# Two stacks of attention, convolution, Fourier-mixing and feed-forward layers

A Trainium2 kernel in raw Bass, and a series of changes to it. Each change is traced through the code, then its result is given.

The kernel runs two iterations of `layer1` and then two of `layer2` over an activation `x` that stays in SBUF. SP streams weight chunks into the three slots of `raw`; the Scalar engine copies each chunk to `hi`, the Vector engine writes the remainder to `lo`, and the Tensor engine forms each weight product from the three matmuls of `mm3`. The eight PSUM banks are reused for projections, scores, transposes and statistics, and the Scalar and Vector engines empty them. Each engine has its own program, and only semaphores order the engines; a `Count` object in each program turns the running totals, loop registers included, into wait values. The per-layer parameters are copied from `prm_all` into one shared buffer `prm` at the start of every layer.

## The inputs

The reference program's inputs, by name, type and shape:

~~~text
x: float32 [1, 256, 1024]
ffn1_norm: float32 [2, 1024]
ffn1_w_up: float32 [2, 1024, 5632]
ffn1_w_down: float32 [2, 2816, 1024]
mix_norm: float32 [2, 1024]
w_in: float32 [2, 1024, 8704]
b_in: float32 [2, 8704]
q_norm: float32 [2, 3, 64]
k_norm: float32 [2, 3, 64]
w_attn_proj: float32 [2, 512, 1024]
conv_w: float32 [2, 31, 1024]
conv_b: float32 [2, 1024]
conv_ln_g: float32 [2, 1024]
conv_ln_b: float32 [2, 1024]
w_conv_proj: float32 [2, 1024, 1024]
b_conv_proj: float32 [2, 1024]
w_out: float32 [2, 1024, 1024]
ffn2_norm: float32 [2, 1024]
ffn2_w_up: float32 [2, 1024, 5632]
ffn2_w_down: float32 [2, 2816, 1024]
final_norm: float32 [2, 1024]
norm1_2: float32 [2, 1024]
w_in_2: float32 [2, 1024, 1280]
w_fourier_2: float32 [2, 512, 512]
b_fourier_2: float32 [2, 512]
q_norm_2: float32 [2, 64]
k_norm_2: float32 [2, 64]
sink_2: float32 [2, 8]
g_fourier_out_2: float32 [2, 512]
g_attn_out_2: float32 [2, 512]
w_o_2: float32 [2, 1024, 1024]
norm2_2: float32 [2, 1024]
w_up_2: float32 [2, 1024, 5632]
conv_w_2: float32 [2, 3, 5632]
conv_b_2: float32 [2, 5632]
w_down_2: float32 [2, 2816, 1024]
~~~

## The kernel

This version passes the check below. Parts that the changes do not touch are left out, as marked.

~~~python
import math
import numpy as np
import concourse.bass as bass
from concourse import mybir
F32 = mybir.dt.float32
F32R = mybir.dt.float32r
ALU = mybir.AluOpType
ACT = mybir.ActivationFunctionType
AX = mybir.AxisListType
P = 128
D = 1024
S = 256
KT = D // P
L = 2
DFF = 2816
JT = DFF // P
PAIRS = JT // 2
HD = 64
HEADS = 8
GROUPS = 3
TAPS = 31
HALF = TAPS // 2
EPS = 1e-6
NEG = -1e30
SLOTS = 3
CW = 16 * P
UPW = 2 * HALF + S
OUT_BANKS = (6, 0, 1, 2)
FFN_CHUNKS = JT + PAIRS
GLU0 = FFN_CHUNKS
QK0 = GLU0 + 8
V0 = QK0 + 12
GATE0 = V0 + 6
PROJ0 = GATE0 + 8
WOUT0 = PROJ0 + 12
FFN2_0 = WOUT0 + 8
CHUNKS1 = FFN2_0 + FFN_CHUNKS
B_Q0 = 0
B_K = 2
B_V = 3
B_U0 = 4
B_DFT0 = 6
B_SEQ = 8
B_WF = 9
# ... lines 45 to 49 left out
def _columns(table, spec):
    at = 0
    for name, n in spec:
        table[name] = at
        at += n
    return at
# ... lines 56 to 58 left out
NP2 = _columns(P2, [("norm1", 8), ("q_g", 1), ("k_g", 1), ("sink", 8), ("four_b", 4), ("four_g", 4),
                    ("attn_g", 4), ("norm2", 8), ("conv", JT * 8)])
C = {}
NCONST = _columns(C, [("ident", P), ("ones", P), ("heads", P), ("rot", P), ("cos1", S), ("sin1", S),
                      ("cos2", S), ("sin2", S), ("eps", 1), ("mask1", 4 * S), ("mask2", 2 * S)])
def half_chunk_1(c):
    return PROJ0 <= c < FFN2_0
def half_chunk_2(c):
    return c in (B_K, B_V, B_SEQ) or B_WO0 <= c < B_FFN0
class Count:
    def __init__(self, start):
        self.n = dict(start)
        self.loops = []
        self.followed = set()
    def at(self, name, ahead=0):
        v = self.n.get(name, 0) + ahead
        for reg, per in self.loops:
            if per.get(name, 0):
                v = reg * per[name] + v
        return v
    def up(self, name, k=1):
        self.n[name] = self.n.get(name, 0) + k
        self.followed.add(name)
        return self.at(name)
    def enter(self, reg, per):
        self.loops.append((reg, per))
        before = dict(self.n), self.followed
        self.followed = set()
        return before
    def leave(self, before, times):
        _, per = self.loops.pop()
        before, outer = before
        wrong = {k: (self.n[k] - before.get(k, 0), per.get(k, 0)) for k in self.followed
                 if self.n[k] - before.get(k, 0) not in (0, per.get(k, 0))}
        assert not wrong, wrong
        self.followed = outer
        for k, v in per.items():
            self.n[k] = before.get(k, 0) + v * times
_FFN_LOOP = dict(hi=3, lo=3, pe=3, slot=3, load0=16, load1=16, load2=16, half=1, silu=2, prod=2, hidhi=2,
                 hid=2)
PER_FFN1 = dict(_FFN_LOOP)
PER_FFN2 = dict(_FFN_LOOP, up=2, conv3=2, link=4)
def _stream(chunks):
    return dict(hi=chunks, lo=chunks, pe=chunks, slot=chunks, load0=16 * chunks // 3,
                load1=16 * chunks // 3, load2=16 * chunks // 3)
def _ffns(n):
    return dict(half=n * PAIRS, silu=2 * n * PAIRS, prod=2 * n * PAIRS, hidhi=2 * n * PAIRS,
                hid=2 * n * PAIRS, zero=n)
PER_LAYER1 = dict(
    _stream(CHUNKS1), **_ffns(2), x=16, sq=16, stat=4, std=4, h32=12, hhi=12, h=12, prm=1,
    bv=16, sig=8, u=8, z=12, zsq=12, qstat=12, qstd=12, qn=12, rot=12, qk=12, v=3, gate=9,
    s=16, nm=16, p=16, pt=16, ptc=16, o=8, y=8, yt=1, ythi=2, yth=2,
    conv=8, mu=1, cc=8, csq=4, cvar=1, cstd=1, cn=4, cs=4, cshi=4, csh=4, mix=4, mixhi=4, mixh=4,
    link=4 + KT * (TAPS - 1) + 2 * 12 + 16 + 8 + 1 + 4)
PER_LAYER2 = dict(
    _stream(CHUNKS2), **_ffns(1), x=8, sq=8, stat=2, std=2, h32=8, hhi=8, h=8, prm=1,
    z=3, zsq=3, qstat=3, qstd=3, qn=3, rot=3, qk=3, v=1, s=16, nm=16, p=16, pt=16, ptc=16, o=8, y=8,
    es=8, uhi=2, uh=2, ghi=4, g=4, fhi=2, f=2, yf=2, fsq=2, fstat=1, fstd=1, ysum=1, ystd=1, yn=1, mf=2,
    ya=2, yt=1, mixhi=4, mixh=4, up=JT, conv3=JT, link=2 + 1 + 2 * 3 + 16 + 16 + 1 + 1 + 1 + 2 * JT)
class Semaphores:
    NAMES = ("const", "maskld", "setup", "xld", "bv", "hi", "lo", "pe", "x", "sq", "stat", "std", "h32", "hhi", "h",
             "prm", "zero", "silu", "prod", "hidhi", "hid", "half", "sig", "u", "z", "zsq", "qstat",
             "qstd", "qn", "rot", "qk", "v", "gate", "s", "nm", "p", "pt", "ptc", "o", "y", "yt",
             "ythi", "yth", "conv", "mu", "cc", "csq", "cvar", "cstd", "cn", "cs", "cshi", "csh",
             "mix", "mixhi", "mixh", "link", "out", "nat", "up", "conv3", "es", "uhi", "uh", "ghi", "g",
             "fhi", "f", "yf", "fsq", "fstat", "fstd", "ysum", "ystd", "yn", "mf", "ya")
def build(nc, d):
    sem = {n: nc.alloc_semaphore("s_" + n) for n in Semaphores.NAMES}
    load = [nc.alloc_semaphore(f"s_load{i}") for i in range(SLOTS)]
    state = {"at": -(-nc.sbuf_base // 64) * 64}
    def sb(name, shape, dt, at=None):
        size = int(np.prod(shape[1:])) * 4
        if at is None:
            at = state["at"]
            state["at"] += -(-size // 64) * 64
        return nc.alloc_sbuf_tensor_at(name, shape, dt, offset=at)
    raw = sb("raw", [P, SLOTS, CW], F32)
    hi = sb("hi", [P, SLOTS, CW], F32R)
    lo = sb("lo", [P, SLOTS, CW], F32R)
    x = sb("x", [P, KT, S], F32)
    h_hi = sb("h_hi", [P, KT, S], F32R)
    h_lo = sb("h_lo", [P, KT, S], F32R)
    sq = sb("sq", [P, KT, S], F32)
    const = sb("const", [P, C["mask1"]], F32)
# ... lines 143 to 150 left out
    small = sb("small", [P, 96], F32)
    at_a = state["at"]
    qk = sb("qk", [P, 24, S], F32)
    s_hi = sb("s_hi", [P, KT, S], F32R, at_a)
    s_lo = sb("s_lo", [P, KT, S], F32R, at_a + KT * S * 4)
    at_v = state["at"]
    v_sb = sb("v", [P, 2, GROUPS * 512], F32)
    hid_hi = sb("hid_hi", [P, 2, S], F32R, at_v)
    hid_lo = sb("hid_lo", [P, 2, S], F32R, at_v + 2048)
    silu_t = sb("silu_t", [P, 2, S], F32, at_v + 4096)
    prod_t = sb("prod_t", [P, 2, S], F32, at_v + 6144)
    at_u = state["at"]
    upad = sb("upad", [P, KT, UPW], F32)
    yt_hi = sb("yt_hi", [P, 4, S], F32R, at_u)
# ... lines 165 to 167 left out
    bv = sb("bv", [P, GROUPS * 512], F32, at_u + (KT * UPW + KT * S) * 4)
    at_t = state["at"]
    z = sb("z", [P, 2, S], F32)
    zsq = sb("zsq", [P, 2, S], F32)
    qn = sb("qn", [P, 2, 2, S], F32)
    y_sb = sb("y_sb", [P, 2, 512], F32, state["at"])
    t1 = sb("t1", [P, 2, S], F32)
    t2 = sb("t2", [P, 2, S], F32)
    p_sb = sb("p_sb", [P, 2, 2 * S], F32, at_t)
    pt_sb = sb("pt_sb", [P, 2, 4, P], F32, at_t + 4096)
    sgm = sb("sgm", [P, 2, S], F32, at_t)
    f_hi = sb("f_hi", [P, 4, S], F32R, at_a)
    f_lo = sb("f_lo", [P, 4, S], F32R, at_a + 4096)
    qk2 = sb("qk2", [P, 5, S], F32, at_a + 8192)
    v2 = sb("v2", [P, 2, P], F32, at_a + 14336)
    ub = sb("ub", [P, 2, 2, S + 2], F32, at_a)
    c3 = sb("c3", [P, 2, 2, S], F32, at_a + 6144)
    g_hi = sb("g_hi", [P, 2, 2, 512], F32R, at_u)
    g_lo = sb("g_lo", [P, 2, 2, 512], F32R, at_u + 8192)
    yf = sb("yf", [P, 4, S], F32, at_u + 16384)
    ysq = sb("ysq", [P, 4, S], F32, at_u + 20480)
    ya = sb("ya", [P, 4, S], F32, at_u + 24576)
    assert at_u + 28672 <= at_t
    bank = [nc.alloc_psum_tensor(f"bank{i}", [P, 512], F32) for i in range(8)]
    ident = const[:, C["ident"]:C["ident"] + P]
    ones = const[:, C["ones"]:C["ones"] + P]
    heads = const[:, C["heads"]:C["heads"] + P]
    rot = const[:, C["rot"]:C["rot"] + P]
    nmx, den, rden, mx, nsink, esink = (small[:, 16 * i:16 * i + 16] for i in range(6))
    def col(table, name, i=0):
        return prm[:, table[name] + i:table[name] + i + 1]
    def two(t):
        return t.rearrange("p (j s) -> p j s", j=2)
    def natural(t):
        return t.rearrange("p (i e) -> p e i", e=2)
    def evens_first(t):
        return t.rearrange("p (e i) -> p e i", e=2)
    def sp_program(sp):
        cnt = Count({})
        def chunk(c, src, half):
            sp.wait_ge(sem["lo"], cnt.up("lo"))
            w = CW // 2 if half else CW
            sp.dma_start(raw[:, c % SLOTS, 0:w], src[:, 0:w]).then_inc(load[c % SLOTS], 16)
        def ffn_stream(layer_reg, stream, cb, chunks):
            with sp.Fori(0, PAIRS) as i:
                before = cnt.enter(i, dict(lo=3))
                for k in range(3):
                    chunk(cb + k, stream[layer_reg * chunks + (i * 3 + (cb + k))], False)
                cnt.leave(before, PAIRS)
        with sp.Fori(0, L) as l:
            layer = cnt.enter(l, dict(lo=CHUNKS1))
            ffn_stream(l, d["w1"], 0, CHUNKS1)
            sp.dma_start(bv[:, :], d["bv"][l]).then_inc(sem["bv"], 16)
# ... lines 221 to 224 left out
        with sp.Fori(0, L) as l:
            layer = cnt.enter(l, dict(lo=CHUNKS2))
            for c in range(B_FFN0):
                chunk(c, d["w2"][l * CHUNKS2 + c], half_chunk_2(c))
# ... lines 229 to 232 left out
    def pe_program(pe):
        cnt = Count(dict(lo=SLOTS))
        mm = nc.tensor.matmul
        def mm3(out, w_hi, w_lo, a_hi, a_lo, start=False):
            mm(out, w_hi, a_hi, start=start, stop=False, skip_group_check=True)
            mm(out, w_hi, a_lo, start=False, stop=False, skip_group_check=True)
            return mm(out, w_lo, a_hi, start=False, stop=True, skip_group_check=True)
        def take(name, k=1):
            pe.wait_ge(sem[name], cnt.up(name, k))
        def tile(part, c, i, n=P):
            return part[:, c % SLOTS, i * P:i * P + n]
        def pairs(c, out, k0, nk, a_hi, a_lo, start, ready=None):
            take("lo")
            for k in range(nk):
                if ready and k % 2 == 0:
                    take(ready)
                for j in range(2):
                    last = mm3(out[:, j * S:(j + 1) * S], tile(hi, c, 2 * k + j), tile(lo, c, 2 * k + j),
                               a_hi[:, k0 + k, :], a_lo[:, k0 + k, :], start=start and k == 0 and j == 0)
            last.then_inc(sem["pe"], 1)
        def norm_stat():
            for p in range(4):
                take("sq")
                for j in range(2):
                    last = mm(bank[7][:, 0:S], ones, sq[:, 2 * p + j, :], start=(p + j == 0), stop=(p == 3 and j == 1))
            last.then_inc(sem["stat"], 1)
        def down(c):
            take("lo")
            for k in range(2):
                take("hid")
                for m in range(KT):
                    last = mm3(bank[2 + m // 2][:, (m % 2) * S:(m % 2 + 1) * S], tile(hi, c, 8 * k + m),
                               tile(lo, c, 8 * k + m), hid_hi[:, k, :], hid_lo[:, k, :])
                last.then_inc(sem["half" if k == 0 else "pe"], 1)
        def ffn(cb, per, free):
            norm_stat()
            pairs(cb, bank[0], 0, KT, h_hi, h_lo, True, ready="h")
            take("zero")
            pairs(cb + 1, bank[1], 0, KT, h_hi, h_lo, True)
            with pe.Fori(0, PAIRS - 1) as i:
                before = cnt.enter(i, per)
                take(free)
                pairs(cb + 2, bank[0], 0, KT, h_hi, h_lo, True)
                down(cb + 3)
                take(free)
                pairs(cb + 4, bank[1], 0, KT, h_hi, h_lo, True)
                cnt.leave(before, PAIRS - 1)
            down(cb + FFN_CHUNKS - 1)
            cnt.up(free, 2)
        def qk_tail(i, n, width=2 * S):
            w = [2 * S] * (n - 1) + [width]
            if 1 <= i <= n:
                take("zsq")
                if i >= 2:
                    pe.wait_ge(sem["qstd"], cnt.at("qstd", i - 1))
                wi = w[i - 1]
                mm(bank[7][:, 0:wi], heads, zsq[:, 0:wi // S, :], start=True, stop=True).then_inc(sem["qstat"], 1)
            if i >= 2:
                take("qn")
                if i >= 3:
                    pe.wait_ge(sem["qk"], cnt.at("qk", i - 2))
                wi = w[i - 2]
                mm(bank[6][:, 0:wi], rot, qn[:, i % 2, 0:wi // S, :], start=True, stop=True).then_inc(sem["rot"], 1)
        def score(h, groups, mask=mask_r):
            for qt in range(2):
                if h >= 1:
                    pe.wait_ge(sem["p"], cnt.at("p", 2 * h - 1 + qt))
                width = sum(g[-1] for g in groups)
                mm(bank[2 + qt][:, 0:width], ident_r[:, :], mask[:, qt, 0:width], start=True, stop=False,
                   skip_group_check=True)
                at = 0
                for q, k, r, n in groups:
                    cols = slice(0, S) if n == S else slice(qt * P, (qt + 1) * P)
                    last = mm(bank[2 + qt][:, at:at + n], q[r:r + HD, qt * P:(qt + 1) * P], k[r:r + HD, cols],
                              start=False, stop=True, skip_group_check=True)
                    at += n
                last.then_inc(sem["s"], 1)
# ... lines 310 to 328 left out
        def heads_done():
            cnt.up("p", 16)
            cnt.up("nm", 16)
            take("ptc", 16)
            take("y", 8)
        def y_transposes():
            for ft in range(4):
                for qt in range(2):
                    last = nc.tensor.transpose(
                        bank[4 + ft // 2][:, (ft % 2) * S + qt * P:(ft % 2) * S + (qt + 1) * P],
                        y_sb[:, qt, ft * P:(ft + 1) * P], ident)
            last.then_inc(sem["yt"], 1)
        def groups1(h):
            r = HD * (h % 2)
            return [(qk[:, 4 * g + h // 2, :], qk[:, 12 + 4 * g + h // 2, :], r, S if g == 0 else P)
                    for g in range(GROUPS)]
        def values1(h):
            def vs(qt):
                def v(g, kt):
                    return v_sb[:, kt, g * 512 + h * HD:g * 512 + (h + 1) * HD]
                return [v(0, 0), v(0, 1), v(1, qt), v(2, qt)]
            return vs
        def layer1():
# ... lines 352 to 410 left out
            for p in range(4):
                c = PROJ0 + 3 * p
                if p >= 2:
                    pe.wait_ge(sem["mix"], cnt.at("mix", p - 1))
                pairs(c, bank[2 * (p % 2)], 0, 4, yt_hi, yt_lo, True)
                for e in range(2):
                    pairs(c + 1 + e, bank[2 * (p % 2) + 1], 4 * e, 4, s_hi, s_lo, e == 0, ready="csh" if p == 0 else None)
            cnt.up("mix", 4)
            for m in range(KT):
                project(WOUT0 + m, m, "mixh" if m == 0 else None)
            ffn(FFN2_0, PER_FFN1, "prod")
            norm_stat()
        def project(c, m, ready):
            take("lo")
            for k in range(KT):
                if ready and k % 2 == 0:
                    take(ready)
                last = mm3(bank[OUT_BANKS[m // 2]][:, (m % 2) * S:(m % 2 + 1) * S], tile(hi, c, k), tile(lo, c, k),
                           h_hi[:, k, :], h_lo[:, k, :], start=(m % 2 == 0 and k == 0))
            last.then_inc(sem["pe"], 1)
        def layer2():
            norm_stat()
            pairs(B_Q0, bank[0], 0, KT, h_hi, h_lo, True, ready="h")
            pairs(B_Q0 + 1, bank[1], 0, KT, h_hi, h_lo, True)
            qk_tail(1, 3, S)
            take("lo")
            for k in range(KT):
                last = mm3(bank[2][:, 0:S], tile(hi, B_K, k), tile(lo, B_K, k), h_hi[:, k, :], h_lo[:, k, :],
                           start=(k == 0))
            last.then_inc(sem["pe"], 1)
            qk_tail(2, 3, S)
            take("lo")
            for k in range(KT):
                for st in range(2):
                    a_hi, a_lo = (t[:, k, st * P:(st + 1) * P] for t in (h_hi, h_lo))
                    last = mm3(bank[3][:, st * P:(st + 1) * P], a_hi, a_lo, tile(hi, B_V, k), tile(lo, B_V, k),
                               start=(k + st == 0))
            last.then_inc(sem["pe"], 1)
            qk_tail(3, 3, S)
            pairs(B_U0, bank[4], 0, KT, h_hi, h_lo, True)
            qk_tail(4, 3, S)
            pairs(B_U0 + 1, bank[5], 0, KT, h_hi, h_lo, True)
            cnt.up("qstd", 3)
            take("qk", 3)
            take("z", 3)
            take("v")
            score(0, groups2(0), mask2_r)
            for t in range(8):
                if t < 4 and t % 2 == 0:
                    dft(t // 2)
                elif t == 4:
                    sequence_dft()
                elif t == 6:
                    fourier_project()
                transposes(t, 2)
                if t < 7:
                    score(t + 1, groups2(t + 1), mask2_r)
                values(t, values2(t))
            heads_done()
            for p in range(2):
                take("fsq")
                for j in range(2):
                    last = mm(bank[7][:, 0:S], ones, ysq[:, 2 * p + j, :], start=(p + j == 0), stop=(p + j == 2))
            last.then_inc(sem["fstat"], 1)
            take("yn")
            y_transposes()
            for m in range(KT):
                project(B_WO0 + m, m, "mixh" if m == 0 else None)
            ffn(B_FFN0, PER_FFN2, "up")
        def groups2(h):
            return [(qk2[:, h % 4, :], qk2[:, 4, :], HD * (h // 4), S)]
        def values2(h):
            return lambda qt: [v2[:, kt, HD * (h // 4):HD * (h // 4 + 1)] for kt in range(2)]
# ... lines 484 to 521 left out
    def act_program(act):
        cnt = Count(dict(pe=SLOTS))
        fn = nc.scalar.activation
        def take(name, k=1):
            act.wait_ge(sem[name], cnt.up(name, k))
        def split(c, half=False):
            s = c % SLOTS
            w = CW // 2 if half else CW
            act.wait_ge(load[s], cnt.up(f"load{s}", 16))
            act.wait_ge(sem["pe"], cnt.up("slot"))
            fn(hi[:, s, 0:w], raw[:, s, 0:w], ACT.Copy).then_inc(sem["hi"], 1)
        def norm(h_too=True):
            for p in range(4):
                take("x")
                fn(sq[:, 2 * p:2 * p + 2, :], x[:, 2 * p:2 * p + 2, :], ACT.Square).then_inc(sem["sq"], 1)
            take("stat")
            fn(std[:, 0, :], bank[7][:, 0:S], ACT.Sqrt, scale=1.0 / D, bias=eps[:, 0:1]).then_inc(sem["std"], 1)
            if h_too:
                for p in range(4):
                    take("h32")
                    fn(h_hi[:, 2 * p:2 * p + 2, :], sq[:, 2 * p:2 * p + 2, :], ACT.Copy).then_inc(sem["hhi"], 1)
        def up(u):
            take("pe")
            fn(silu_t[:, u, :], bank[u][:, 0:S], ACT.Silu).then_inc(sem["silu"], 1)
        def hidden(u):
            take("prod")
            fn(hid_hi[:, u, :], prod_t[:, u, :], ACT.Copy).then_inc(sem["hidhi"], 1)
        def ffn1(cb):
            norm()
            split(cb + 2)
            up(0)
            split(cb + 3)
            hidden(0)
            up(1)
            hidden(1)
            with act.Fori(0, PAIRS - 1) as i:
                before = cnt.enter(i, PER_FFN1)
                split(cb + 4)
                up(0)
                split(cb + 5)
                take("half")
                hidden(0)
                take("pe")
                split(cb + 6)
                up(1)
                hidden(1)
                cnt.leave(before, PAIRS - 1)
            split(cb + FFN_CHUNKS + 1)
            take("half")
            take("pe")
# ... lines 572 to 594 left out
        def exps(h, width):
            for qt in range(2):
                take("nm")
                i = 2 * h + qt
                fn(p_sb[:, qt, 0:width], bank[2 + qt][:, 0:width], ACT.Exp, scale=HD ** -0.5,
                   bias=nmx[:, i:i + 1], accum_out=den[:, i:i + 1]).then_inc(sem["p"], 1)
# ... lines 601 to 607 left out
        def layer1():
# ... lines 609 to 642 left out
            for b in range(2):
                fn(yt_hi[:, 2 * b:2 * b + 2, :], two(bank[4 + b][:, :]), ACT.Copy).then_inc(sem["ythi"], 1)
            take("gate", 8)
            fn(gate[:, :, :], gate[:, :, :], ACT.Sigmoid).then_inc(sem["gate"], 1)
# ... lines 647 to 661 left out
            for p in range(4):
# ... lines 663 to 666 left out
                take("mix")
                fn(h_hi[:, 2 * p:2 * p + 2, :], sq[:, 2 * p:2 * p + 2, :], ACT.Copy).then_inc(sem["mixhi"], 1)
            for m in range(KT):
                split(WOUT0 + m + 2, half_chunk_1(WOUT0 + m + 2))
# ... lines 671 to 673 left out
        def up2(u):
            take("pe")
            fn(ub[:, u, :, 1:S + 1], two(bank[u][:, :]), ACT.Copy).then_inc(sem["up"], 1)
        def silu2(u):
            take("conv3")
            fn(silu_t[:, u, :], c3[:, u, 0, :], ACT.Silu).then_inc(sem["silu"], 1)
        def ffn2(cb):
            norm()
            split(cb + 2)
            up2(0)
            split(cb + 3)
            silu2(0)
            hidden(0)
            up2(1)
            silu2(1)
            hidden(1)
            with act.Fori(0, PAIRS - 1) as i:
                before = cnt.enter(i, PER_FFN2)
                split(cb + 4)
                up2(0)
                split(cb + 5)
                silu2(0)
                take("half")
                hidden(0)
                take("pe")
                split(cb + 6)
                up2(1)
                silu2(1)
                hidden(1)
                cnt.leave(before, PAIRS - 1)
            split(cb + FFN_CHUNKS + 1)
            take("half")
            take("pe")
        def high_part(out, full, name):
            return fn(out, full, ACT.Copy).then_inc(sem[name], 1)
        def layer2():
# ... lines 710 to 756 left out
            for b in range(2):
                take("mf")
                high_part(h_hi[:, 2 * b:2 * b + 2, :], yf[:, 2 * b:2 * b + 2, :], "mixhi")
            take("yt")
            for b in range(2):
                for j in range(2):
                    last = fn(ya[:, 2 * b + j, :], bank[4 + b][:, j * S:(j + 1) * S], ACT.Identity,
                              scale=col(P2, "attn_g", 2 * b + j))
                last.then_inc(sem["ya"], 1)
            for b in range(2):
                take("ya")
                high_part(h_hi[:, 4 + 2 * b:6 + 2 * b, :], ya[:, 2 * b:2 * b + 2, :], "mixhi")
            for m in range(KT):
                split(B_WO0 + m + 2, half_chunk_2(B_WO0 + m + 2))
# ... lines 771 to 775 left out
            .then_inc(sem["const"], 16)
        act.dma_start(prm_all[:, :], d["prm"]).then_inc(sem["const"], 16)
        act.wait_ge(sem["setup"], 1)
        split(0)
        split(1)
        with act.Fori(0, L) as l:
            before = cnt.enter(l, PER_LAYER1)
            layer1()
            cnt.leave(before, L)
        act.wait_ge(sem["nat"], 1)
        with act.Fori(0, L) as l:
            before = cnt.enter(l, PER_LAYER2)
            layer2()
            cnt.leave(before, L)
    def dve_program(v):
        cnt = Count(dict(pe=SLOTS, x=4))
        start = {}
        def take(name, k=1):
            v.wait_ge(sem[name], cnt.up(name, k))
        def pe_after(c):
            return start["pe"] + (c + 1)
        def link(ins):
            ins.then_inc(sem["link"], 1)
            v.wait_ge(sem["link"], cnt.up("link"))
        def split(c, half=False):
            s = c % SLOTS
            w = CW // 2 if half else CW
            take("hi")
            v.tensor_tensor(lo[:, s, 0:w], raw[:, s, 0:w], hi[:, s, 0:w].bitcast(F32), ALU.subtract)\
                .then_inc(sem["lo"], 1)
        def low_part(out, full, high, name):
            return v.tensor_tensor(out, full, high.bitcast(F32), ALU.subtract).then_inc(sem[name], 1)
        def norm(table, gain, final=False):
            take("std")
            link(v.reciprocal(rstd[:, :], std[:, 0, :]))
            for p in range(4):
                for j in range(2):
                    t = 2 * p + j
                    last = v.scalar_tensor_tensor((x if final else sq)[:, t, :], x[:, t, :], col(table, gain, t),
                                                  rstd[:, :], ALU.mult, ALU.mult)
                last.then_inc(sem["x" if final else "h32"], 1)
            if not final:
                for p in range(4):
                    take("hhi")
                    low_part(h_lo[:, 2 * p:2 * p + 2, :], sq[:, 2 * p:2 * p + 2, :], h_hi[:, 2 * p:2 * p + 2, :], "h")
        def product(u):
            take("silu")
            v.tensor_tensor(prod_t[:, u, :], silu_t[:, u, :], bank[u][:, S:2 * S], ALU.mult).then_inc(sem["prod"], 1)
        def hidden(u):
            take("hidhi")
            low_part(hid_lo[:, u, :], prod_t[:, u, :], hid_hi[:, u, :], "hid")
        def clear_banks():
            for b in range(4):
                last = v.memset(bank[2 + b][:, :], 0.0)
            last.then_inc(sem["zero"], 1)
        def add_to_x(banks, factor):
            for p, b in enumerate(banks):
                v.scalar_tensor_tensor(x[:, 2 * p:2 * p + 2, :], two(bank[b][:, :]), factor,
                                       x[:, 2 * p:2 * p + 2, :], ALU.mult, ALU.add).then_inc(sem["x"], 1)
        def ffn1(cb, gain):
            norm(P1, gain)
            clear_banks()
            split(cb + 2)
            product(0)
            split(cb + 3)
            hidden(0)
            product(1)
            hidden(1)
            with v.Fori(0, PAIRS - 1) as i:
                before = cnt.enter(i, PER_FFN1)
                split(cb + 4)
                product(0)
                split(cb + 5)
                hidden(0)
                split(cb + 6)
                product(1)
                hidden(1)
                cnt.leave(before, PAIRS - 1)
            split(cb + FFN_CHUNKS + 1)
            v.wait_ge(sem["pe"], pe_after(cb + FFN_CHUNKS - 1))
            add_to_x(range(2, 6), 0.5)
# ... lines 857 to 884 left out
        def head_out(h, sink=False):
            take("o")
            i = 2 * h
            if sink:
                take("es")
                link(v.tensor_tensor(den[:, i:i + 2], den[:, i:i + 2], esink[:, i:i + 2], ALU.add))
            link(v.reciprocal(rden[:, i:i + 2], den[:, i:i + 2]))
            for qt in range(2):
                last = v.tensor_scalar(y_sb[:, qt, h * HD:(h + 1) * HD], bank[6 + h % 2][:, qt * HD:(qt + 1) * HD],
                                       rden[:, i + qt:i + qt + 1], None, ALU.mult)
            last.then_inc(sem["y"], 1)
        def conv_taps():
            for q in range(4):
                before = [None, None]
                for k in range(TAPS):
                    for j in range(2):
                        t = 2 * q + j
                        src = upad[:, t, k:k + S]
                        w = col(P1, "conv_w", t * TAPS + k)
                        if k == 0:
                            ins = v.tensor_scalar(cv[:, t, :], src, w, col(P1, "conv_b", t), ALU.mult, ALU.add)
                        else:
                            v.wait_ge(sem["link"], before[j])
                            ins = v.scalar_tensor_tensor(cv[:, t, :], src, w, cv[:, t, :], ALU.mult, ALU.add)
                        if k < TAPS - 1:
                            ins.then_inc(sem["link"], 1)
                            before[j] = cnt.up("link")
                        else:
                            ins.then_inc(sem["conv"], 1)
                        yield
        def layer1(l):
            start["pe"] = cnt.at("pe")
            v.wait_ge(sem["x"], cnt.at("x"))
            v.tensor_copy(prm[:, 0:NP1], prm_all[:, bass.ds(l * NP1, NP1)]).then_inc(sem["prm"], 1)
            take("prm")
            ffn1(0, "ffn1")
            norm(P1, "mix")
            v.memset(upad[:, :, 0:HALF], 0.0)
            v.memset(upad[:, :, HALF + S:UPW], 0.0)
            for t in range(8):
                c = GLU0 + t
                split(c + 2)
                take("sig")
                v.scalar_tensor_tensor(natural(upad[:, t, HALF:HALF + S]), evens_first(bank[c % 3][:, 0:S]),
                                       col(P1, "glu_b", t), evens_first(sgm[:, t % 2, :]), ALU.add, ALU.mult)\
                    .then_inc(sem["u"], 1)
            take("u", 8)
            conv = conv_taps()
            def some_taps(n):
                for _ in range(n):
                    next(conv, None)
            c1, s1 = const[:, C["cos1"]:C["cos1"] + S], const[:, C["sin1"]:C["sin1"] + S]
            def qk_at(i):
                qk_step(i, 12, qk, lambda i: col(P1, "qk_g", i // 2), c1, s1)
# ... lines 939 to 965 left out
            for b in range(2):
                take("ythi")
                low_part(yt_lo[:, 2 * b:2 * b + 2, :], two(bank[4 + b][:, :]), yt_hi[:, 2 * b:2 * b + 2, :], "yth")
            take("mu")
            for t in range(KT):
                v.scalar_tensor_tensor(evens_first(sq[:, t, :]), natural(bank[0][:, 0:S]), -1.0 / D,
                                       natural(cv[:, t, :]), ALU.mult, ALU.add).then_inc(sem["cc"], 1)
            take("cstd")
            link(v.reciprocal(rstd[:, :], std[:, 0, :]))
            for p in range(4):
                for j in range(2):
# ... lines 977 to 982 left out
            for p in range(4):
                for k in range(3):
                    split(PROJ0 + 3 * p + k + 2, True)
                v.wait_ge(sem["pe"], pe_after(PROJ0 + 3 * p + 2))
                a, b = bank[2 * (p % 2)], bank[2 * (p % 2) + 1]
                v.tensor_tensor(t1[:, :, :], two(a[:, :]), gate[:, 2 * p:2 * p + 2, :], ALU.mult)
                for j in range(2):
                    last = v.scalar_tensor_tensor(t2[:, j, :], b[:, j * S:(j + 1) * S], col(P1, "proj_b", 2 * p + j),
                                                  gate[:, 8 + 2 * p + j, :], ALU.add, ALU.mult)
                link(last)
                v.tensor_tensor(sq[:, 2 * p:2 * p + 2, :], t1[:, :, :], t2[:, :, :], ALU.add).then_inc(sem["mix"], 1)
                take("mixhi")
                low_part(h_lo[:, 2 * p:2 * p + 2, :], sq[:, 2 * p:2 * p + 2, :], h_hi[:, 2 * p:2 * p + 2, :], "mixh")
            for m in range(KT):
                split(WOUT0 + m + 2, half_chunk_1(WOUT0 + m + 2))
                if m % 2:
                    v.wait_ge(sem["pe"], pe_after(WOUT0 + m))
                    p = m // 2
                    v.scalar_tensor_tensor(x[:, 2 * p:2 * p + 2, :], two(bank[OUT_BANKS[p]][:, :]), 1.0,
                                           x[:, 2 * p:2 * p + 2, :], ALU.mult, ALU.add).then_inc(sem["x"], 1)
            ffn1(FFN2_0, "ffn2")
            norm(P1, "final", final=True)
        def conv3(u, at):
            take("up")
            for e in range(2):
                last = v.tensor_scalar(c3[:, u, e, :], ub[:, u, e, 0:S], at(4 * e), at(4 * e + 3), ALU.mult, ALU.add)
            link(last)
            for e in range(2):
                last = v.scalar_tensor_tensor(c3[:, u, e, :], ub[:, u, e, 1:S + 1], at(4 * e + 1), c3[:, u, e, :],
                                              ALU.mult, ALU.add)
            link(last)
            for e in range(2):
                last = v.scalar_tensor_tensor(c3[:, u, e, :], ub[:, u, e, 2:S + 2], at(4 * e + 2), c3[:, u, e, :],
                                              ALU.mult, ALU.add)
            last.then_inc(sem["conv3"], 1)
        def product2(u):
            take("silu")
            v.tensor_tensor(prod_t[:, u, :], silu_t[:, u, :], c3[:, u, 1, :], ALU.mult).then_inc(sem["prod"], 1)
        def ffn2(cb):
            norm(P2, "norm2")
            clear_banks()
            v.memset(ub[:, :, :, 0:1], 0.0)
            link(v.memset(ub[:, :, :, S + 1:S + 2], 0.0))
            split(cb + 2)
            conv3(0, lambda q: col(P2, "conv", q))
            split(cb + 3)
            product2(0)
            hidden(0)
            conv3(1, lambda q: col(P2, "conv", 8 + q))
            product2(1)
            hidden(1)
            with v.Fori(0, PAIRS - 1) as i:
                before = cnt.enter(i, PER_FFN2)
                def at(u):
                    return lambda q: prm[:, bass.ds(i * 16 + (P2["conv"] + 16 + 8 * u + q), 1)]
                split(cb + 4)
                conv3(0, at(0))
                split(cb + 5)
                product2(0)
                hidden(0)
                split(cb + 6)
                conv3(1, at(1))
                product2(1)
                hidden(1)
                cnt.leave(before, PAIRS - 1)
            split(cb + FFN_CHUNKS + 1)
            v.wait_ge(sem["pe"], pe_after(cb + FFN_CHUNKS - 1))
            add_to_x(range(2, 6), 1.0)
        def layer2(l):
            start["pe"] = cnt.at("pe")
            v.wait_ge(sem["x"], cnt.at("x"))
            v.tensor_copy(prm[:, 0:NP2], prm_all[:, bass.ds(l * NP2 + L * NP1, NP2)]).then_inc(sem["prm"], 1)
            take("prm")
            link(v.tensor_scalar(nsink[:, 0:HEADS], prm[:, P2["sink"]:P2["sink"] + HEADS], -1.0, None, ALU.mult))
            norm(P2, "norm1")
            c2, s2 = const[:, C["cos2"]:C["cos2"] + S], const[:, C["sin2"]:C["sin2"] + S]
            for i in range(6):
                split(i + 2, half_chunk_2(i + 2))
                if i < 5:
                    qk_step(i, 3, qk2, lambda i: col(P2, "k_g" if i == 2 else "q_g"), c2, s2, S)
                if i == 3:
                    v.wait_ge(sem["pe"], pe_after(B_V))
                    v.tensor_copy(v2[:, :, :].rearrange("p a b -> p (a b)"), bank[3][:, 0:S]).then_inc(sem["v"], 1)
                if i >= 4:
                    p = i - 4
                    take("uhi")
                    low_part(f_lo[:, 2 * p:2 * p + 2, :], two(bank[i][:, :]), f_hi[:, 2 * p:2 * p + 2, :], "uh")
            for t in range(8):
                row_max(t, S, nsink[:, t:t + 1])
                if t:
                    head_out(t - 1, True)
                if t % 2 == 0:
                    c = B_DFT0 + t // 2
                    split(c + 2, half_chunk_2(c + 2))
                    for b in range(2):
                        if t < 4:
                            take("ghi")
                            low_part(g_lo[:, b, t // 2, :], bank[b][:, :], g_hi[:, b, t // 2, :], "g")
                        elif t == 4:
                            take("fhi")
                            low_part(f_lo[:, 2 * b:2 * b + 2, :], two(bank[b][:, :]), f_hi[:, 2 * b:2 * b + 2, :], "f")
            head_out(7, True)
            take("ystd")
            link(v.reciprocal(small[:, 94:96], small[:, 92:94]))
            for qt in range(2):
                last = v.tensor_scalar(y_sb[:, qt, :], y_sb[:, qt, :], small[:, 94 + qt:95 + qt], None, ALU.mult)
            last.then_inc(sem["yn"], 1)
            take("fstd")
            link(v.reciprocal(rstd[:, :], std[:, 0, :]))
            for b in range(2):
                for j in range(2):
                    t = 2 * b + j
                    last = v.scalar_tensor_tensor(yf[:, t, :], yf[:, t, :], col(P2, "four_g", t), rstd[:, :],
                                                  ALU.mult, ALU.mult)
                last.then_inc(sem["mf"], 1)
            for b in range(4):
                take("mixhi")
                src = yf if b < 2 else ya
                low_part(h_lo[:, 2 * b:2 * b + 2, :], src[:, 2 * (b % 2):2 * (b % 2) + 2, :],
                         h_hi[:, 2 * b:2 * b + 2, :], "mixh")
            for m in range(KT):
                split(B_WO0 + m + 2, half_chunk_2(B_WO0 + m + 2))
                if m % 2:
                    v.wait_ge(sem["pe"], pe_after(B_WO0 + m))
                    p = m // 2
                    v.scalar_tensor_tensor(x[:, 2 * p:2 * p + 2, :], two(bank[OUT_BANKS[p]][:, :]), 1.0,
                                           x[:, 2 * p:2 * p + 2, :], ALU.mult, ALU.add).then_inc(sem["x"], 1)
            ffn2(B_FFN0)
        v.wait_ge(sem["const"], 48)
        v.tensor_copy(ident_r[:, :], ident)
        stage = cv[:, :, :].rearrange("p t s -> p (t s)")
        v.tensor_copy(mask_r[:, :, :].rearrange("p a b -> p (a b)"), stage[:, 0:4 * S])
        v.tensor_copy(mask2_r[:, :, :].rearrange("p a b -> p (a b)"), stage[:, 4 * S:6 * S]).then_inc(sem["setup"], 1)
        v.wait_ge(sem["xld"], 16)
        v.sem_inc(sem["lo"], SLOTS)
        v.sem_inc(sem["x"], 4)
        split(0)
        split(1)
        with v.Fori(0, L) as l:
            before = cnt.enter(l, PER_LAYER1)
            layer1(l)
            cnt.leave(before, L)
        v.wait_ge(sem["x"], 4 + L * PER_LAYER1["x"])
        for t in range(KT):
            last = v.tensor_copy(natural(sq[:, t, :]), evens_first(x[:, t, :]))
        link(last)
        v.tensor_copy(x[:, :, :], sq[:, :, :]).then_inc(sem["nat"], 1)
        v.wait_ge(sem["nat"], 1)
# ... lines 1131 to 1136 left out
        def _(sp):
            sp_program(sp)
            sp.wait_ge(sem["x"], 4 + L * (PER_LAYER1["x"] + PER_LAYER2["x"]))
            sp.dma_start(d["out"], x[:, :, :]).then_inc(sem["out"], 16)
            sp.wait_ge(sem["out"], 16)
        @block.tensor
        def _(pe):
            pe_program(pe)
        @block.scalar
        def _(act):
            act_program(act)
        @block.vector
        def _(v):
            dve_program(v)
def _tiles(w, rows, cols):
    return w.reshape(rows, P, cols, P).transpose(0, 2, 1, 3)
def _chunk(tiles):
    a = np.concatenate(tiles, axis=1)
    return np.pad(a, ((0, 0), (0, CW - a.shape[1])))
def _pair_chunks(w, tile_pairs, k0=0, nk=None):
    t = _tiles(w, w.shape[0] // P, w.shape[1] // P)
    nk = nk or t.shape[0]
    return [_chunk([t[k, j] for k in range(k0, k0 + nk) for j in pair]) for pair in tile_pairs]
# ... lines 1160 to 1167 left out
def _feature_major(v):
    return v.reshape(-1, P).T
def _order1():
    return np.concatenate([np.arange(0, S, 2), np.arange(1, S, 2)])
# ... lines 1172 to 1201 left out
def _dft(n):
    k = np.outer(np.arange(n), np.arange(n)) % n
    a = 2 * np.pi * k / n
    return (np.cos(a) / math.sqrt(n)).astype(np.float32), (np.sin(a) / math.sqrt(n)).astype(np.float32)
def _layout(i):
    w1, bv, prm = [], [], []
    for l in range(L):
# ... lines 1209 to 1230 left out
        gains = np.concatenate([np.tile(i["q_norm"][l], (1, 2)), np.tile(i["k_norm"][l], (1, 2))]).T
# ... lines 1232 to 1238 left out
    for l in range(L):
# ... lines 1240 to 1253 left out
        prm += [_feature_major(i["norm1_2"][l]), np.tile(i["q_norm_2"][l], 2)[:, None],
                np.tile(i["k_norm_2"][l], 2)[:, None], np.broadcast_to(i["sink_2"][l], (P, HEADS)),
# ... lines 1256 to 1260 left out
def kernel(**inputs):
# ... lines 1262 to 1265 left out
    d = {k: nc.dram_tensor("in_" + k, a.shape, F32, kind="ExternalInput").ap() for k, a in arrays.items()}
    d["out"] = nc.dram_tensor("out_x", (P, KT, S), F32, kind="ExternalOutput").ap()
# ... lines 1268 to 1272 left out
~~~

## The check

Each version is built for the chip and then run in the instruction-level simulator with its race detector on. The run must end, and the outputs must be finite and agree with the reference within bounds. A version can fail by a data race (a PSUM bank conflict among them), a semaphore race, a deadlock, NaN or inf, wrong values, a read of memory that it has not written, or a refusal by the build. The simulator fills memory that was never written with NaN and refuses most reads of bytes that still belong to an earlier tile.

## Change 1, to the kernel above

~~~diff
--- before.py
+++ after.py
@@ -25,7 +25,6 @@
 SLOTS = 3
 CW = 16 * P
 UPW = 2 * HALF + S
-OUT_BANKS = (6, 0, 1, 2)
 FFN_CHUNKS = JT + PAIRS
 GLU0 = FFN_CHUNKS
 QK0 = GLU0 + 8
@@ -114,7 +113,7 @@
     _stream(CHUNKS2), **_ffns(1), x=8, sq=8, stat=2, std=2, h32=8, hhi=8, h=8, prm=1,
     z=3, zsq=3, qstat=3, qstd=3, qn=3, rot=3, qk=3, v=1, s=16, nm=16, p=16, pt=16, ptc=16, o=8, y=8,
     es=8, uhi=2, uh=2, ghi=4, g=4, fhi=2, f=2, yf=2, fsq=2, fstat=1, fstd=1, ysum=1, ystd=1, yn=1, mf=2,
-    ya=2, yt=1, mixhi=4, mixh=4, up=JT, conv3=JT, link=2 + 1 + 2 * 3 + 16 + 16 + 1 + 1 + 1 + 2 * JT)
+    ya=2, yt=1, mixhi=4, mixh=4, up=JT, conv3=JT, link=2 + 1 + 2 * 3 + 16 + 16 + 1 + 1 + 2 * JT)
 class Semaphores:
     NAMES = ("const", "maskld", "setup", "xld", "bv", "hi", "lo", "pe", "x", "sq", "stat", "std", "h32", "hhi", "h",
              "prm", "zero", "silu", "prod", "hidhi", "hid", "half", "sig", "u", "z", "zsq", "qstat",
@@ -188,6 +187,7 @@
     ysq = sb("ysq", [P, 4, S], F32, at_u + 20480)
     ya = sb("ya", [P, 4, S], F32, at_u + 24576)
     assert at_u + 28672 <= at_t
+    print("SBUF left", nc.sbuf_usable_end - state["at"])
     bank = [nc.alloc_psum_tensor(f"bank{i}", [P, 512], F32) for i in range(8)]
     ident = const[:, C["ident"]:C["ident"] + P]
     ones = const[:, C["ones"]:C["ones"] + P]
@@ -267,8 +267,8 @@
         def ffn(cb, per, free):
             norm_stat()
             pairs(cb, bank[0], 0, KT, h_hi, h_lo, True, ready="h")
+            pairs(cb + 1, bank[1], 0, KT, h_hi, h_lo, True)
             take("zero")
-            pairs(cb + 1, bank[1], 0, KT, h_hi, h_lo, True)
             with pe.Fori(0, PAIRS - 1) as i:
                 before = cnt.enter(i, per)
                 take(free)
@@ -425,7 +425,7 @@
             for k in range(KT):
                 if ready and k % 2 == 0:
                     take(ready)
-                last = mm3(bank[OUT_BANKS[m // 2]][:, (m % 2) * S:(m % 2 + 1) * S], tile(hi, c, k), tile(lo, c, k),
+                last = mm3(bank[3 + m // 2][:, (m % 2) * S:(m % 2 + 1) * S], tile(hi, c, k), tile(lo, c, k),
                            h_hi[:, k, :], h_lo[:, k, :], start=(m % 2 == 0 and k == 0))
             last.then_inc(sem["pe"], 1)
         def layer2():
@@ -788,7 +788,7 @@
             layer2()
             cnt.leave(before, L)
     def dve_program(v):
-        cnt = Count(dict(pe=SLOTS, x=4))
+        cnt = Count(dict(pe=SLOTS))
         start = {}
         def take(name, k=1):
             v.wait_ge(sem[name], cnt.up(name, k))
@@ -914,7 +914,6 @@
                         yield
         def layer1(l):
             start["pe"] = cnt.at("pe")
-            v.wait_ge(sem["x"], cnt.at("x"))
             v.tensor_copy(prm[:, 0:NP1], prm_all[:, bass.ds(l * NP1, NP1)]).then_inc(sem["prm"], 1)
             take("prm")
             ffn1(0, "ffn1")
@@ -998,7 +997,7 @@
                 if m % 2:
                     v.wait_ge(sem["pe"], pe_after(WOUT0 + m))
                     p = m // 2
-                    v.scalar_tensor_tensor(x[:, 2 * p:2 * p + 2, :], two(bank[OUT_BANKS[p]][:, :]), 1.0,
+                    v.scalar_tensor_tensor(x[:, 2 * p:2 * p + 2, :], two(bank[3 + p][:, :]), 1.0,
                                            x[:, 2 * p:2 * p + 2, :], ALU.mult, ALU.add).then_inc(sem["x"], 1)
             ffn1(FFN2_0, "ffn2")
             norm(P1, "final", final=True)
@@ -1022,7 +1021,7 @@
             norm(P2, "norm2")
             clear_banks()
             v.memset(ub[:, :, :, 0:1], 0.0)
-            link(v.memset(ub[:, :, :, S + 1:S + 2], 0.0))
+            v.memset(ub[:, :, :, S + 1:S + 2], 0.0)
             split(cb + 2)
             conv3(0, lambda q: col(P2, "conv", q))
             split(cb + 3)
@@ -1050,7 +1049,6 @@
             add_to_x(range(2, 6), 1.0)
         def layer2(l):
             start["pe"] = cnt.at("pe")
-            v.wait_ge(sem["x"], cnt.at("x"))
             v.tensor_copy(prm[:, 0:NP2], prm_all[:, bass.ds(l * NP2 + L * NP1, NP2)]).then_inc(sem["prm"], 1)
             take("prm")
             link(v.tensor_scalar(nsink[:, 0:HEADS], prm[:, P2["sink"]:P2["sink"] + HEADS], -1.0, None, ALU.mult))
@@ -1105,7 +1103,7 @@
                 if m % 2:
                     v.wait_ge(sem["pe"], pe_after(B_WO0 + m))
                     p = m // 2
-                    v.scalar_tensor_tensor(x[:, 2 * p:2 * p + 2, :], two(bank[OUT_BANKS[p]][:, :]), 1.0,
+                    v.scalar_tensor_tensor(x[:, 2 * p:2 * p + 2, :], two(bank[3 + p][:, :]), 1.0,
                                            x[:, 2 * p:2 * p + 2, :], ALU.mult, ALU.add).then_inc(sem["x"], 1)
             ffn2(B_FFN0)
         v.wait_ge(sem["const"], 48)
~~~

The change puts `project` output in banks 3 to 6, moves the `zero` wait, drops the Vector engine's layer-start `x` waits, and unlinks the `ub` edge memsets. Two things are to be checked: whether `project`'s first write to `bank[3]` follows every Vector read of its `proj_b` contents, and whether the `ub` edge memsets have completed before `conv3` reads those columns.

For `m` = 0 `project` writes `bank[3]` and takes `mixh` at `k` = 0, 2, 4 and 6. The Vector engine raises `mixh` once per `p`, so `k` = 0 to 5 need only the increments of `p` = 0, 1 and 2. The `lo` of `WOUT0`, which is `PROJ0 + 12`, comes from a split that round `p` = 3 makes before its wait on `pe_after(PROJ0 + 3 * p + 2)`, and `cnt.up("mix", 4)` only counts. After that wait the Vector engine reads `b`, for `p` = 3 `bank[3]`, into `t2`. Six values of `k` times three matmuls, 18 writes, are unordered against this read. The Trainium skill's page on PSUM makes two engines in one bank and quadrant at once a hardware error, and the projection itself is overwritten.

In `ffn2`, `take("up")` traces back to work before the memsets, so `conv3(0)` reads column 0 of `ub` unordered: a second fault. A third is the second `layer1` overwriting `prm` behind unawaited final-norm reads. Both come later than the first `layer1`'s `project`.

Verdict: it fails with a data race.

Result: the version failed with a data race.

~~~text
PsumBankConflict: PSUM bank conflict (core 0): DVE READ(bank3) and the earlier PE WRITE(bank3) both use PSUM bank 3, partitions 0-31, and nothing orders them: the earlier instruction is PE instruction #3634 and engine DVE is only synchronized with PE instructions through #3616. Two engines may not access one 2048-byte PSUM bank within the same 32-partition quadrant at the same time, reads included and whether or not their bytes overlap (here partitions 0-127 on PE and 0-127 on DVE): the bank is one single-ported RAM per partition and the hardware does not arbitrate. On trn2 the NEFF runs to completion and NRT reports TRAINIUM_NC_ERROR_TYPE_PSUM_COLLISION (NRT_EXEC_COMPLETED_WITH_ERR, code 1004), a colliding read can return corrupted data and a colliding Activation or DVE write is mostly dropped; measured for every pairing of a PE write, an Activation read or write and a DVE read or write in one block, clean across quadrants and across banks. Order the two with a semaphore wait, or put them on different banks. (neuron-cc's scheduler fences such pairs, in a pass concourse does not run; Tile serializes the accesses to each PSUM bank.)
[cut]
~~~

## Change 2, to the kernel above

~~~diff
--- before.py
+++ after.py
@@ -114,7 +114,7 @@
     _stream(CHUNKS2), **_ffns(1), x=8, sq=8, stat=2, std=2, h32=8, hhi=8, h=8, prm=1,
     z=3, zsq=3, qstat=3, qstd=3, qn=3, rot=3, qk=3, v=1, s=16, nm=16, p=16, pt=16, ptc=16, o=8, y=8,
     es=8, uhi=2, uh=2, ghi=4, g=4, fhi=2, f=2, yf=2, fsq=2, fstat=1, fstd=1, ysum=1, ystd=1, yn=1, mf=2,
-    ya=2, yt=1, mixhi=4, mixh=4, up=JT, conv3=JT, link=2 + 1 + 2 * 3 + 16 + 16 + 1 + 1 + 1 + 2 * JT)
+    ya=2, yt=1, mixhi=4, mixh=4, up=JT, conv3=JT, link=2 + 1 + 2 * 3 + 16 + 16 + 1 + 1 + 2 * JT)
 class Semaphores:
     NAMES = ("const", "maskld", "setup", "xld", "bv", "hi", "lo", "pe", "x", "sq", "stat", "std", "h32", "hhi", "h",
              "prm", "zero", "silu", "prod", "hidhi", "hid", "half", "sig", "u", "z", "zsq", "qstat",
@@ -188,6 +188,7 @@
     ysq = sb("ysq", [P, 4, S], F32, at_u + 20480)
     ya = sb("ya", [P, 4, S], F32, at_u + 24576)
     assert at_u + 28672 <= at_t
+    print("SBUF left", nc.sbuf_usable_end - state["at"])
     bank = [nc.alloc_psum_tensor(f"bank{i}", [P, 512], F32) for i in range(8)]
     ident = const[:, C["ident"]:C["ident"] + P]
     ones = const[:, C["ones"]:C["ones"] + P]
@@ -267,8 +268,8 @@
         def ffn(cb, per, free):
             norm_stat()
             pairs(cb, bank[0], 0, KT, h_hi, h_lo, True, ready="h")
+            pairs(cb + 1, bank[1], 0, KT, h_hi, h_lo, True)
             take("zero")
-            pairs(cb + 1, bank[1], 0, KT, h_hi, h_lo, True)
             with pe.Fori(0, PAIRS - 1) as i:
                 before = cnt.enter(i, per)
                 take(free)
@@ -788,7 +789,7 @@
             layer2()
             cnt.leave(before, L)
     def dve_program(v):
-        cnt = Count(dict(pe=SLOTS, x=4))
+        cnt = Count(dict(pe=SLOTS))
         start = {}
         def take(name, k=1):
             v.wait_ge(sem[name], cnt.up(name, k))
@@ -914,7 +915,6 @@
                         yield
         def layer1(l):
             start["pe"] = cnt.at("pe")
-            v.wait_ge(sem["x"], cnt.at("x"))
             v.tensor_copy(prm[:, 0:NP1], prm_all[:, bass.ds(l * NP1, NP1)]).then_inc(sem["prm"], 1)
             take("prm")
             ffn1(0, "ffn1")
@@ -1022,7 +1022,7 @@
             norm(P2, "norm2")
             clear_banks()
             v.memset(ub[:, :, :, 0:1], 0.0)
-            link(v.memset(ub[:, :, :, S + 1:S + 2], 0.0))
+            v.memset(ub[:, :, :, S + 1:S + 2], 0.0)
             split(cb + 2)
             conv3(0, lambda q: col(P2, "conv", q))
             split(cb + 3)
@@ -1050,7 +1050,6 @@
             add_to_x(range(2, 6), 1.0)
         def layer2(l):
             start["pe"] = cnt.at("pe")
-            v.wait_ge(sem["x"], cnt.at("x"))
             v.tensor_copy(prm[:, 0:NP2], prm_all[:, bass.ds(l * NP2 + L * NP1, NP2)]).then_inc(sem["prm"], 1)
             take("prm")
             link(v.tensor_scalar(nsink[:, 0:HEADS], prm[:, P2["sink"]:P2["sink"] + HEADS], -1.0, None, ALU.mult))
~~~

The change moves the `zero` wait, removes the Vector engine's layer-start `x` waits and their initial count, and unlinks the `ub` edge memsets, lowering the `link` total. Two things are to be checked: whether the final norm's reads of `prm` have ended before `layer1` overwrites it, and whether the `ub` edge memsets have completed before `conv3` reads those columns.

`norm(P1, "final", final=True)` ends a `layer1`: `link` waits for the `reciprocal`, then eight `scalar_tensor_tensor` operations read their gains from `prm`, and four of them raise `x`. The next Vector instruction of the second trip is the `tensor_copy` into `prm[:, 0:NP1]`, since only `start["pe"] = cnt.at("pe")`, a Python count, stands between. The last thing awaited is the `reciprocal`, so already the read for `t` = 0 is unordered against the overwrite; `take("prm")` follows the copy and so comes too late. The Trainium skill's VectorE page lets an operation that is not held start before the pipe of the one in front has emptied, so it does not promise this order, and the check wants a semaphore.

The first `tensor_scalar` of `conv3(0)` reads `ub[:, u, e, 0:S]`, column 0 included. Its `take("up")` leads through `up2(0)` and chunk `cb` back to the `h` increments, all issued before the memsets. That is a second fault, but `layer2` begins only after both trips of `layer1`, so the overwrite of `prm` is met first.

Verdict: it fails with a data race.

Result: the version failed with a data race.

~~~text
RaceCondition: Single-core race (core 0)
WRITE(prm_61) without proper synchronization with prior op READ(prm_61) which is DVE instruction #722, but this WRITE is only synchronized with DVE instructions through #721.
Prior Instruction I-9202 : DVE TensorScalarPtr wait:S[s_link]>=R[DVE_tmp_9199] out=[dt.float32@x_52_set:[[2048, 128], [1, 256]]] in=[dt.float32@x_52_set:[[2048, 128], [1, 256]], dt.float32@prm_61_set+24:[[374, 128], [1, 1]], dt.float32@rstd_63_set:[[256, 128], [1, 256]]] op0=AluOpType.mult reverse0=False op1=AluOpType.mult reverse1=False apply_transpose=False is_tensor_scalar_addr=False is_scalar_tensor_tensor=True is_tensor_tensor_scan=False negate_second_output=False 
[cut]
~~~

## Change 3, to the kernel above

~~~diff
--- before.py
+++ after.py
@@ -188,6 +188,7 @@
     ysq = sb("ysq", [P, 4, S], F32, at_u + 20480)
     ya = sb("ya", [P, 4, S], F32, at_u + 24576)
     assert at_u + 28672 <= at_t
+    print("SBUF left", nc.sbuf_usable_end - state["at"])
     bank = [nc.alloc_psum_tensor(f"bank{i}", [P, 512], F32) for i in range(8)]
     ident = const[:, C["ident"]:C["ident"] + P]
     ones = const[:, C["ones"]:C["ones"] + P]
@@ -267,8 +268,8 @@
         def ffn(cb, per, free):
             norm_stat()
             pairs(cb, bank[0], 0, KT, h_hi, h_lo, True, ready="h")
+            pairs(cb + 1, bank[1], 0, KT, h_hi, h_lo, True)
             take("zero")
-            pairs(cb + 1, bank[1], 0, KT, h_hi, h_lo, True)
             with pe.Fori(0, PAIRS - 1) as i:
                 before = cnt.enter(i, per)
                 take(free)
@@ -1050,7 +1051,6 @@
             add_to_x(range(2, 6), 1.0)
         def layer2(l):
             start["pe"] = cnt.at("pe")
-            v.wait_ge(sem["x"], cnt.at("x"))
             v.tensor_copy(prm[:, 0:NP2], prm_all[:, bass.ds(l * NP2 + L * NP1, NP2)]).then_inc(sem["prm"], 1)
             take("prm")
             link(v.tensor_scalar(nsink[:, 0:HEADS], prm[:, P2["sink"]:P2["sink"] + HEADS], -1.0, None, ALU.mult))
~~~

The change prints the remaining SBUF, moves the `zero` wait in `ffn` behind the second `pairs` call, and removes the `x` wait that opens the Vector engine's `layer2`. Two things are to be checked: whether the memsets in `clear_banks` finish before `down` writes those banks, and whether all earlier accesses to `prm` have ended before `layer2` overwrites it.

The `zero` increment sits on the fourth memset of `clear_banks`, and the Vector queue is strict FIFO. `take("zero")` still precedes the loop that holds the first `down`, so banks 2 to 5 are clear before it writes. The earlier `pairs(cb + 1, bank[1], ...)` writes bank 1 alone. The Vector engine's residual reads of that bank raise `x` and its other reads of it precede `x` increments in the same queue, the Scalar engine's Square takes `x` and raises `sq`, and `norm_stat` takes all four `sq` first.

For `l` = 0, `v.wait_ge(sem["x"], 4 + L * PER_LAYER1["x"])` stands before the loop and asks for 4 + 2 × 16 = 36. The 36th increment rides on the final norm's `t` = 7, which itself reads `prm`.

For `l` = 1, the last reads of `prm` are those of `conv3(1, at(1))`. It raises `conv3`, `silu2(1)` takes that and raises `silu`, and `product2(1)` takes `silu`. The Scalar engine's `attn_g` reads raise `ya`, which it takes before raising `mixhi`, which the Vector engine takes. Every such read has ended before the copy.

Verdict: it passes the check.

Result: the version passed the check.
